# A change to a kernel

A Trainium2 kernel in Tile. Each change is traced through the code before it is run; then its result is given, and at the end why.

## The reference

~~~python
import math
import jax, jax.numpy as jnp
from jax import lax
import numpy as np
D_MODEL = 1024
BATCH = 1
SEQ = 1024
DEPTH = 2
N_A = DEPTH // 2
N_B = DEPTH - N_A
CHUNK = 128
D_GATE = D_MODEL
N_GROUPS = 8
GROUP_DIM = D_GATE // N_GROUPS
N_HEADS = 8
HEAD_DIM = 64
V_DIM = 2 * HEAD_DIM
QK_WIDTH = N_HEADS * 2 * HEAD_DIM
V_WIDTH = N_HEADS * V_DIM
Q_BLOCK = 128
D_FF = int(math.ceil(8 * D_MODEL / 3 / 256) * 256)
EPS = 1e-6
kernel_name = "yoco_gmlp_diffattn_alibi_swiglu"
def _alibi_slopes(n):
    return np.array([2.0 ** (-8.0 * (i + 1) / n) for i in range(n)], dtype=np.float32)
def _lambda_init(layer_idx):
    return 0.8 - 0.6 * math.exp(-0.3 * layer_idx)
def rms_norm(x, g):
    xf = x.astype(jnp.float32)
    y = xf * lax.rsqrt(jnp.mean(xf * xf, axis=-1, keepdims=True) + EPS)
    return (y * g.astype(jnp.float32)).astype(x.dtype)
def layer_norm_gain(x, g):
    xf = x.astype(jnp.float32)
    mu = jnp.mean(xf, axis=-1, keepdims=True)
    var = jnp.mean(jnp.square(xf - mu), axis=-1, keepdims=True)
    return ((xf - mu) * lax.rsqrt(var + EPS) * g.astype(jnp.float32)).astype(x.dtype)
def swiglu(h, w_gu, w_down):
    gu = h @ w_gu
    g, u = jnp.split(gu, 2, axis=-1)
    return (jax.nn.silu(g) * u) @ w_down
def gmlp_mixer(h, w_in, v_gain, w_sp, b_sp, w_out):
    B, S, _ = h.shape
    uv = jax.nn.gelu(h @ w_in)
    u, v = jnp.split(uv, 2, axis=-1)
    v = layer_norm_gain(v, v_gain)
    v = v.reshape(B, S // CHUNK, CHUNK, N_GROUPS, GROUP_DIM)
    causal = jnp.tril(jnp.ones((CHUNK, CHUNK), dtype=w_sp.dtype))
    z = jnp.einsum('gts,bcsgd->bctgd', w_sp * causal, v)
    z = z + b_sp.T[None, None, :, :, None]
    return (u * z.reshape(B, S, D_GATE)) @ w_out
def shared_kv(x, g, w_kv):
    B, S, _ = x.shape
    kv = rms_norm(x, g) @ w_kv
    k = kv[..., :QK_WIDTH].reshape(B, S, N_HEADS, 2, HEAD_DIM).transpose(0, 2, 3, 1, 4)
    v = kv[..., QK_WIDTH:].reshape(B, S, N_HEADS, V_DIM).transpose(0, 2, 1, 3)
    return k, v
def diff_attention(h, k, v, w_q, lam_vecs, subln, w_o, lambda_init):
    B, S, _ = h.shape
    n_blk = S // Q_BLOCK
    q = (h @ w_q).reshape(B, S, N_HEADS, 2, HEAD_DIM)
    q = q.reshape(B, n_blk, Q_BLOCK, N_HEADS, 2, HEAD_DIM).transpose(1, 0, 3, 4, 2, 5)
    lf = lam_vecs.astype(jnp.float32)
    lam = jnp.exp(jnp.sum(lf[0] * lf[1])) - jnp.exp(jnp.sum(lf[2] * lf[3])) + lambda_init
    slopes = jnp.asarray(_alibi_slopes(N_HEADS))
    scale = HEAD_DIM ** -0.5
    kf = k.astype(jnp.float32)
    vf = v.astype(jnp.float32)
    key_pos = jnp.arange(S, dtype=jnp.int32)
    def block(args):
        qb, bi = args
        q_pos = bi * Q_BLOCK + jnp.arange(Q_BLOCK, dtype=jnp.int32)
        dist = (q_pos[:, None] - key_pos[None, :]).astype(jnp.float32)
        bias = -slopes[:, None, None] * dist[None]
        s = jnp.einsum('bhitd,bhisd->bhits', qb.astype(jnp.float32), kf) * scale
        s = s + bias[None, :, None]
        s = jnp.where((dist >= 0)[None, None, None], s, -jnp.inf)
        p = jax.nn.softmax(s, axis=-1)
        a = p[:, :, 0] - lam * p[:, :, 1]
        return jnp.einsum('bhts,bhsd->bhtd', a, vf)
    o = lax.map(block, (q, jnp.arange(n_blk, dtype=jnp.int32)))
    o = o.transpose(1, 0, 3, 2, 4).reshape(B, S, N_HEADS, V_DIM).astype(h.dtype)
    o = rms_norm(o, subln) * (1.0 - lambda_init)
    return o.reshape(B, S, V_WIDTH) @ w_o
def setup_inputs(seed: int = 0) -> dict:
    key = jax.random.key(seed)
    ks = jax.random.split(key, 20)
    f32 = jnp.float32
    def w(k, shape, fan_in):
        return jax.random.normal(k, shape, f32) * (fan_in ** -0.5)
    def gain(k, shape):
        return 1.0 + 0.05 * jax.random.normal(k, shape, f32)
    return {
        "x": jax.random.normal(ks[0], (BATCH, SEQ, D_MODEL), f32),
        "a_norm": gain(ks[1], (N_A, D_MODEL)),
        "a_w_in": w(ks[2], (N_A, D_MODEL, 2 * D_GATE), D_MODEL),
        "a_v_norm": gain(ks[3], (N_A, D_GATE)),
        "a_w_sp": w(ks[4], (N_A, N_GROUPS, CHUNK, CHUNK), CHUNK),
        "a_b_sp": 1.0 + 0.1 * jax.random.normal(ks[5], (N_A, N_GROUPS, CHUNK), f32),
        "a_w_out": w(ks[6], (N_A, D_GATE, D_MODEL), D_GATE),
        "ffn_norm": gain(ks[7], (DEPTH, D_MODEL)),
        "ffn_w_gu": w(ks[8], (DEPTH, D_MODEL, 2 * D_FF), D_MODEL),
        "ffn_w_down": w(ks[9], (DEPTH, D_FF, D_MODEL), D_FF),
        "kv_norm": gain(ks[10], (D_MODEL,)),
        "kv_w": w(ks[11], (D_MODEL, QK_WIDTH + V_WIDTH), D_MODEL),
        "b_norm": gain(ks[12], (N_B, D_MODEL)),
        "b_w_q": w(ks[13], (N_B, D_MODEL, QK_WIDTH), D_MODEL),
        "b_lambda": 0.1 * jax.random.normal(ks[14], (N_B, 4, HEAD_DIM), f32),
        "b_subln": gain(ks[15], (N_B, V_DIM)),
        "b_w_o": w(ks[16], (N_B, V_WIDTH, D_MODEL), V_WIDTH),
        "final_norm": gain(ks[17], (D_MODEL,)),
    }
def reference(x, a_norm, a_w_in, a_v_norm, a_w_sp, a_b_sp, a_w_out, ffn_norm, ffn_w_gu, ffn_w_down,
              kv_norm, kv_w, b_norm, b_w_q, b_lambda, b_subln, b_w_o, final_norm):
    k = v = None
    for l in range(DEPTH):
        if l < N_A:
            x = x + gmlp_mixer(rms_norm(x, a_norm[l]), a_w_in[l], a_v_norm[l],
                               a_w_sp[l], a_b_sp[l], a_w_out[l])
        else:
            j = l - N_A
            if j == 0:
                k, v = shared_kv(x, kv_norm, kv_w)
            x = x + diff_attention(rms_norm(x, b_norm[j]), k, v, b_w_q[j], b_lambda[j],
                                   b_subln[j], b_w_o[j], _lambda_init(l))
        x = x + swiglu(rms_norm(x, ffn_norm[l]), ffn_w_gu[l], ffn_w_down[l])
    return rms_norm(x, final_norm)
_drawn_inputs = setup_inputs
def setup_inputs(seed=0):
    import zlib
    import numpy as np
    out = dict(_drawn_inputs(seed))
    spreads = {}
    factors = {'b_norm': 2.912}
    for name, (base, spread) in spreads.items():
        noise = np.random.default_rng([zlib.crc32(name.encode()), seed]).standard_normal(out[name].shape)
        drawn = base * np.exp(spread * noise) if base else spread * noise
        out[name] = __import__('jax').numpy.asarray(drawn.astype(out[name].dtype))
    for name, factor in factors.items():
        out[name] = (out[name] * factor).astype(out[name].dtype)
    return out
~~~

## The kernel

This version passes the check below. Parts that the changes do not touch are left out, as marked.

~~~python
import math
from contextlib import ExitStack, contextmanager, nullcontext
import concourse.bass as bass
import concourse.tile as tile
from concourse import mybir
from concourse.masks import make_identity
from concourse._compat import with_exitstack
F32 = mybir.dt.float32
F32R = mybir.dt.float32r
BF16 = mybir.dt.bfloat16
AF = mybir.ActivationFunctionType
ALU = mybir.AluOpType
PSUM = bass.MemoryType.PSUM
P = 128
D = 1024
S = 1024
KD = D // P
NT = S // P
FF = 2816
NF = FF // P
H = 8
EPS = 1e-6
BIG = 3.0e38
AHEAD = 700
MANUAL = {mybir.EngineType.PE}
LAM_INIT = 0.8 - 0.6 * math.exp(-0.3 * 1)
class Tensor:
    def __init__(self, tc, engine):
        self.tc, self.engine, self.kept = tc, engine, None
    def matmul(self, *args, **kw):
        return self._keep(self.engine.matmul(*args, **kw))
    def transpose(self, *args, **kw):
        return self._keep(self.engine.transpose(*args, **kw))
    def _keep(self, i):
        if self.kept is not None:
            self.kept.append(i.ins)
        return i
    @contextmanager
    def keep(self, store, name):
        before = self.kept
        if name:
            self.kept = store.setdefault(name, [])
        yield
        self.kept = before
    def order(self, store, names):
        line = [i for n in names for i in store[n]]
        info = mybir.DependencyInfo(mybir.DependencyClass.NoSync, mybir.DependencyReason.DATA)
        for a, b in zip(line, line[1:]):
            self.tc.add_manual_dep(b, a.name, info, reason="order of issue")
@with_exitstack
def trunk(ctx, tc, out, x, a_norm, w_in, gv, w_spT, b_sp, w_out, ffn_norm, w_gu, w_down,
          kv_norm, w_k, w_v, b_norm, w_q, b_lambda, b_subln, w_o, final_norm):
    nc = tc.nc
    V, A, G = nc.vector, nc.scalar, nc.gpsimd
    T = Tensor(tc, nc.tensor)
    def pool(stack, name, bufs=1, **kw):
        return stack.enter_context(tc.tile_pool(name=name, bufs=bufs, reuse_waits="tile", **kw))
    def right(stack, name, bufs=1):
        return pool(stack, name, bufs, side="right")
    const = ctx.enter_context(tc.tile_pool(name="const", bufs=1))
    sm = pool(ctx, "small", 4)
    xs = pool(ctx, "xs", 8)
    ident = const.tile([P, P], F32, name="ident")
    make_identity(nc, ident)
    mhalf = const.tile([P, 1], F32, name="mhalf")
    V.memset(mhalf, -0.5)
    junk = const.tile([P, D], BF16, name="junk")
    m8 = const.tile([P, NT], F32, name="m8")
    def col(ap, n, name):
        t = const.tile([P, n], F32, name=name)
        nc.sync.dma_start(out=t, in_=ap)
        return t
    def bcast(p, ap, name, n=D, **kw):
        t = p.tile([P, n], F32, name=name, **kw)
        nc.sync.dma_start(out=t, in_=ap.partition_broadcast(P))
        return t
    def new_x(src=None):
        ts = []
        for t in range(NT):
            ts.append(xs.tile([P, D], F32, name="x", tag="xs"))
            if src is not None:
                nc.sync.dma_start(out=ts[t], in_=src[t])
        return ts
    def rstd_of(ss, scale, name):
        m = sm.tile([P, 1], F32, name=name + "_m", tag="s_m")
        V.tensor_scalar(m, ss, scale, EPS, ALU.mult, ALU.add)
        r = sm.tile([P, 1], F32, name=name + "_r", tag="s_r")
        G.tensor_tensor(r, m, mhalf, op=ALU.pow)
        return r
    LEFT, REST = slice(0, 512), slice(512, 1024)
    def norm_first(x, c, t, gain=None, spill=None, late=False):
        if spill is not None:
            nc.sync.dma_start(out=spill[:, c], in_=x[:, c])
        ss = sm.tile([P, 1], F32, name="ss", tag="s_ss")
        A.activation(junk[:, c], x[:, c], AF.Square, accum_out=ss)
        m = m8[:, t:t + 1]
        V.tensor_scalar(m, ss, 1.0 / D, EPS, ALU.mult, ALU.add)
        if gain is not None and not late:
            G.tensor_tensor(x[:, c], x[:, c], gain[:, c], op=ALU.mult)
        return m
    marks = {}
    def norm_last(x, c, m1, gain=None, spill=None, late=False):
# ... lines 103 to 105 left out
        ss = sm.tile([P, 1], F32, name="ss", tag="s_ss")
        A.activation(junk[:, c], x[:, c], AF.Square, accum_out=ss)
        m = sm.tile([P, 1], F32, name="m2", tag="s_m")
        V.scalar_tensor_tensor(m, ss, 1.0 / D, m1, ALU.mult, ALU.add)
        r = sm.tile([P, 1], F32, name="r2", tag="s_r")
# ... lines 111 to 119 left out
    def split(hi, lo, src):
        A.copy(hi, src)
        V.tensor_tensor(lo, src, hi.bitcast(F32), op=ALU.subtract)
    def transpose4(trp, src):
        ps = trp.tile([P, 4, P], F32, name="tr")
        for k in range(4):
            T.transpose(ps[:, k], src[:, k * P:(k + 1) * P], ident)
        return ps
    def split_T(trp, src, hi, lo, t):
        c = slice((t % 4) * P, (t % 4) * P + P)
        for j in range(2):
            ps = transpose4(trp, src[:, j * 512:j * 512 + 512])
            split(hi[:, 4 * j:4 * j + 4, c], lo[:, 4 * j:4 * j + 4, c], ps)
    def new_hT(*pools):
        hi, lo = [], []
        for h in range(2):
            hp = pools[h % len(pools)]
            hi.append(hp.tile([P, KD, 512], F32R, name="hT_hi", tag="hT"))
            lo.append(hp.tile([P, KD, 512], F32R, name="hT_lo", tag="hT"))
        return hi, lo
    class Pieces:
        def __init__(self, raw_pool, raw_tag, w_pools, pattern):
            self.raw, self.raw_tag, self.w, self.pattern, self.n = raw_pool, raw_tag, w_pools, pattern, 0
        def __call__(self, ap, gain=None, raw=None):
            if raw is None:
                raw = self.raw.tile([P, 1024], F32, name="raw", tag=self.raw_tag)
# ... lines 146 to 148 left out
            hi = p.tile([P, 1024], F32R, name="w_hi")
            lo = p.tile([P, 1024], F32R, name="w_lo")
            if gain is None:
                split(hi, lo, raw)
            elif gain.shape[1] == 2:
                for k in range(2):
                    c = slice(k * 512, k * 512 + 512)
                    A.activation(hi[:, c], raw[:, c], AF.Copy, scale=gain[:, k:k + 1])
                    V.scalar_tensor_tensor(lo[:, c], raw[:, c], gain[:, k:k + 1], hi[:, c].bitcast(F32), ALU.mult, ALU.subtract)
            else:
                v = raw.rearrange("p (k c) -> p k c", c=P)
# ... lines 160 to 162 left out
    def mm3(ps, terms, name=None):
        n = len(terms)
        for i, ((ah, al), (bh, bl)) in enumerate(terms):
            with T.keep(line, name and name + (2 * i // n,)):
                T.matmul(ps, ah, bh, start=(i == 0), stop=False)
                T.matmul(ps, ah, bl, start=False, stop=False)
                T.matmul(ps, al, bh, start=False, stop=(i == n - 1))
    line = {}
    def proj_rows(mmp, hT, get_piece, ncb, post, name):
        hi, lo = hT
        for cb in range(ncb):
            ws = [get_piece(cb, kp) for kp in range(4)]
            for t in range(NT):
                h, c = t // 4, slice((t % 4) * P, (t % 4) * P + P)
                ps = mmp.tile([P, 512], F32, name="mm")
# ... lines 178 to 186 left out
    xscr = [tc.dram_tile([NT, P, D], F32, name=f"xscr{i}") for i in range(4)]
    ascr = [tc.dram_tile([NF, P, S], F32, name=f"ascr{i}") for i in range(2)]
    vscr = tc.dram_tile([H, P, NT, 2 * P], F32R, name="vscr")
    oscr = tc.dram_tile([2, P, H, S], F32R, name="oscr")
    def ffn_up(xt, layer, ascr, xscr):
        with ExitStack() as st:
            order = (("w1", "gain", "T4", "s", "S", "raw1", "raw0", "B11", "pad", "B21"), ("T3", "B22", "T2", "T1"))
            if layer:
                order = (("w1", "gain", "raw1", "raw0", "S", "B11", "T1", "T2", "B21"), ("T3", "B22", "T4", "s"))
            ps = {n: (pool, right)[side](st, f"g{n}{layer}", 2 if n in ("w1", "s") else 1) for side in range(2) for n in order[side]}
            w1, gp, op, sp, raw1, raw0 = (ps[n] for n in ("w1", "gain", "s", "S", "raw1", "raw0"))
            if "pad" in ps:
                ps["pad"].tile([P, 352], F32, name="pad")
            mmp = pool(st, f"gmm{layer}", 2, space=PSUM)
            trp = pool(st, f"gtr{layer}", 2, space=PSUM)
            hi, lo = {}, {}
            for n in ("B11", "B21", "T1", "T2", "B22", "T3", "T4"):
                p = ps[n]
                hi[n] = p.tile([P, 4, 512], F32R, name=n + "h")
                lo[n] = p.tile([P, 4, 512], F32R, name=n + "l")
            gb = bcast(gp, ffn_norm[layer], "gb")
            def put(n, t, src):
                c = slice((t % 4) * P, (t % 4) * P + P)
                with T.keep(line, (layer, n, t)):
                    ps = transpose4(trp, src)
                split(hi[n][:, :, c], lo[n][:, :, c], ps)
            left, rest = LEFT, REST
            sources = {
                "B11": lambda t: xt[t][:, left], "B21": lambda t: xt[t][:, rest], "B22": lambda t: xt[t][:, rest],
                "T1": lambda t: difference(V, xt[t - 4][:, left], xt[t][:, left], xt[t - 4][:, left]),
                "T2": lambda t: difference(V, xt[t - 4][:, left], xt[t][:, rest], xt[t - 4][:, left]),
                "T3": lambda t: xt[t][:, left], "T4": lambda t: xt[t - 4][:, rest]}
            def difference(engine, to, a, b):
                engine.tensor_tensor(to, a, b, op=ALU.subtract)
                return to
            with tc.high_priority(offset=AHEAD):
                for t in range(NT):
                    late = layer == 1 and t < 4
                    m1 = norm_first(xt[t], left, t, gb, xscr[t], late)
                    norm_last(xt[t], rest, m1, gb, xscr[t], late)
                    if t < 6:
                        for n in (("B11", "B21"), ("T1", "T2"))[t // 4]:
                            put(n, t, sources[n](t))
            n_w, n_raw = [0], [0]
            def weight(src):
                i = n_w[0]
                n_w[0] += 1
                if i < 8 or i % 7 < 2:
                    w = w1.tile([P, 2, 4, P], F32R, name="wg")
                else:
                    w = xs.tile([P, 2, 4, P], F32R, name="wg", tag="xs")
                split(w[:, 0], w[:, 1], src)
                return w
            def unit(j, gu, res):
                def product(ps, src, b, start):
                    w = weight(src)
                    for k in range(4):
                        with T.keep(line, (layer, j, gu, b, k // 2)):
                            T.matmul(ps, w[:, 0, k], hi[b][:, k], start=start and k == 0, stop=False, skip_group_check=not start)
                            T.matmul(ps, w[:, 0, k], lo[b][:, k], start=False, stop=False, skip_group_check=not start)
                            T.matmul(ps, w[:, 1, k], hi[b][:, k], start=False, stop=k == 3, skip_group_check=not start)
                raw = (raw1 if n_raw[0] % 2 else raw0).tile([P, 2, 2, 4, P], F32, name="graw")
                n_raw[0] += 1
                nc.sync.dma_start(out=raw.rearrange("p a b k c -> p (a b k c)"), in_=w_gu[layer, j, gu])
                a11, a12, a21, a22 = raw[:, 0, 0], raw[:, 0, 1], raw[:, 1, 0], raw[:, 1, 1]
                s = {n: sp.tile([P, 4, P], F32, name=n) for n in ("S1", "S2", "S3", "S4")}
                G.tensor_tensor(s["S1"], a21, a22, op=ALU.add)
                G.tensor_tensor(s["S2"], s["S1"], a11, op=ALU.subtract)
                G.tensor_tensor(s["S4"], a12, s["S2"], op=ALU.subtract)
                G.tensor_tensor(s["S3"], a11, a21, op=ALU.subtract)
                Z = mmp.tile([P, 512], F32, name="Z")
                Y = mmp.tile([P, 512], F32, name="Y")
                X = mmp.tile([P, 512], F32, name="X")
                def snap(name, src):
                    r = op.tile([P, 512], F32, name=f"{name}{gu}", bufs=2 - gu)
                    A.copy(r, src)
                    return r
                def second():
                    product(Y, a12, "B21", True)
                    V.tensor_tensor(c11, c11, Y, op=ALU.add)
                product(X, a11, "B11", True)
                c11 = snap("c11", X)
                if j == 0:
                    yield
                    second()
                    yield
                product(Z, s["S1"], "T1", True)
                c22 = snap("c22", Z)
                if j == 0:
                    yield
                product(X, s["S2"], "T2", False)
                c12 = snap("c12", X)
                if j:
                    second()
                else:
                    yield
                product(X, s["S3"], "T3", False)
                V.tensor_tensor(c22, c22, X, op=ALU.add)
                product(Z, s["S4"], "B22", False)
                V.tensor_tensor(c12, c12, Z, op=ALU.add)
                product(X, a22, "T4", False)
                res += [c11, c12, X, c22]
            def gate(g):
                c11, c12, X, c22 = g
                c21 = op.tile([P, 512], F32, name="c210")
                for c in (c11, c22, c12):
                    A.activation(c, c, AF.Silu)
                A.activation(c21, X, AF.Silu)
                return c11, c12, c21, c22
            def finish(j, g, u):
                c11, c12, c21, c22 = g
                d11, d12, X, d22 = u
                for c, d, ch, h in ((c11, d11, j, 0), (c22, d22, j + NF // 2, 1), (c12, d12, j, 1), (c21, X, j + NF // 2, 0)):
                    V.tensor_tensor(c, c, d, op=ALU.mult)
                    nc.sync.dma_start(out=ascr[ch, :, h * 512:h * 512 + 512], in_=c)
            g, u = [], []
            first = [unit(0, 0, g), unit(0, 1, u)]
            names = []
            for t in range(NT):
                for half in range(2):
                    names.append((f"x{layer}", 1, t, half))
                    if t > 1:
                        names.append((layer, (("B11", "B21"), ("T1", "T2"))[t > 5][half], t - 2))
            fills = iter((("T1", 6), ("T2", 6), ("B22", 4), ("T1", 7), ("B22", 5), ("T2", 7), ("T3", 4), ("B22", 6),
                          ("T3", 5), ("B22", 7), ("T3", 6), ("T4", 4), ("T3", 7), ("T4", 5), ("T4", 6), ("T4", 7)))
            for b in ("B11", "B21", "T1", "T2"):
                for gu in range(2):
                    next(first[gu])
                    for half in range(2):
                        names.append((layer, 0, gu, b, half))
                        n, t = next(fills)
                        with tc.high_priority(offset=AHEAD):
                            put(n, t, sources[n](t))
                        if n == "T2":
                            for tt in (4, 5, 6) if t == 6 else (7,):
                                p = xt[tt - 4]
                                difference(G, xt[tt][:, left], xt[tt][:, rest], xt[tt][:, left])
                                difference(G, p[:, rest], p[:, rest], p[:, left])
                        names.append((layer, n, t))
            T.order(line, names)
            for _ in first[0]:
                pass
            gg = gate(g)
            for _ in first[1]:
                pass
            finish(0, gg, u)
            for j in range(1, NF // 2):
                g, u = [], []
                for _ in unit(j, 0, g):
                    pass
                gg = gate(g)
                for _ in unit(j, 1, u):
                    pass
                finish(j, gg, u)
            T.order(line, [(layer, NF // 2 - 1, gu, b, half) for gu in range(2)
                           for b in ("B11", "T1", "T2", "B21", "T3", "B22", "T4") for half in range(2)])
    def ffn_down(layer, ascr, xscr, gain, spill, after):
        with ExitStack() as st:
            if layer:
                pool(st, f"dpad{layer}").tile([P, 1024], F32, name="pad")
            d23 = right(st, f"d23{layer}", 2)
            if layer:
                dz = right(st, f"dz{layer}")
                da = pool(st, f"da{layer}")
                db = pool(st, f"db{layer}")
                cp = pool(st, f"comb{layer}", 5)
            else:
                cp = right(st, f"comb{layer}", 5)
                db = right(st, f"db{layer}")
                da = right(st, f"da{layer}")
                dz = right(st, f"dz{layer}")
            psp = [pool(st, f"dps{i}{layer}", 1, space=PSUM) for i in range(2)]
            step_of, last_load = [0], [None]
            half = NF // 2
            def load(js):
                rs = []
                for _ in js:
                    p = (da, db, d23, d23, dz, da, db, dz, d23, d23, db)[step_of[0]]
                    step_of[0] += 1
                    rs.append(p.tile([P, 10, 512], F32, name="draw"))
                for part in range(2):
                    for r, j in zip(rs, js):
                        c, b = j + part * half, 4 * part
                        last_load[0] = nc.sync.dma_start(out=r[:, b:b + 4:2], in_=ascr[c].rearrange("p (h c) -> p h c", h=2))
                        nc.sync.dma_start(out=r[:, b + 1:b + 4:2], in_=w_down[layer, c].rearrange("p (h c) -> p h c", h=2))
                return rs
            def sums(r, which):
                A11, B11, A21, B12, A12, B21, A22, B22, S, T1 = (r[:, i] for i in range(10))
                if which == 0:
                    G.tensor_tensor(S, A21, A22, op=ALU.add)
                    V.tensor_tensor(T1, B12, B11, op=ALU.subtract)
                    G.tensor_tensor(A21, A11, A21, op=ALU.subtract)
                    G.tensor_tensor(B12, B22, B12, op=ALU.subtract)
                elif which == 1:
                    V.tensor_tensor(A11, S, A11, op=ALU.subtract)
                    V.tensor_tensor(B11, B22, T1, op=ALU.subtract)
                elif which == 2:
                    V.tensor_tensor(S, A12, A11, op=ALU.subtract)
                else:
                    G.tensor_tensor(B22, B21, B11, op=ALU.subtract)
            def product(ps, rs, pair, a_first, start, tile_outer=False):
                n = len(rs)
                ops = []
                for r in rs:
                    h = cp.tile([P, 2, 512], F32R, name="ch")
                    l = cp.tile([P, 2, 512], F32R, name="cl")
                    A.copy(h, r[:, pair:pair + 2])
                    V.tensor_tensor(l, r[:, pair:pair + 2], h.bitcast(F32), op=ALU.subtract)
                    ops.append((h, l))
                a, b = (0, 1) if a_first else (1, 0)
                order = [(i, m) for i in range(n) for m in range(4)]
                if tile_outer:
                    order = [(i, m) for m in range(4) for i in range(n)]
                for i, m in order:
                    h, l = ops[i]
                    c = slice(m * P, m * P + P)
                    with T.keep(line, tile_outer and ("down", layer, m)):
                        T.matmul(ps[m], h[:, a, c], h[:, b], start=start and i == 0, stop=False, skip_group_check=not start)
                        T.matmul(ps[m], h[:, a, c], l[:, b], start=False, stop=False, skip_group_check=not start)
                        T.matmul(ps[m], l[:, a, c], h[:, b], start=False, stop=i == n - 1, skip_group_check=not start)
            def add(ps, half, cb):
                for m in range(4):
                    d = xt[half * 4 + m][:, cb * 512:cb * 512 + 512]
                    V.tensor_tensor(d, d, ps[m], op=ALU.add)
            four = lambda p: [p.tile([P, 512], F32, name=f"d{m}") for m in range(4)]
            xt = None
            j0 = 0
            for g, n in enumerate((2, 3, 3, 3)):
                rs = load(range(j0, j0 + n))
                if xt is None:
                    with tc.issue_after(last_load[0].ins):
                        xt = new_x(xscr)
                j0 += n
                last = j0 == half
                px, pz = psp[g % 2], psp[1 - g % 2]
                X = four(px)
                product(X, rs, 0, True, True)
                add(X, 0, 0)
                Z = four(pz)
                for r in rs:
                    sums(r, 0)
                product(Z, rs, 8, True, True)
                add(Z, 1, 1)
                for r in rs:
                    sums(r, 1)
                product(X, rs, 0, True, False)
                add(X, 0, 1)
                for r in rs:
                    sums(r, 2)
                product(Z, rs, 7, False, False)
                add(Z, 0, 1)
                product(X, rs, 2, True, False)
                add(X, 1, 1)
                Y = four(pz)
                product(Y, rs, 4, True, True)
                add(Y, 0, 0)
                for r in rs:
                    sums(r, 3)
                if last:
                    m1 = [norm_first(xt[t], REST, t, gain, spill and spill[t]) for t in range(NT)]
                    for t in range(4):
                        norm_last(xt[t], LEFT, m1[t], gain, spill and spill[t])
                        after(xt, t)
                product(X, rs, 6, True, False, tile_outer=last)
                add(X, 1, 0)
                if last:
                    for t in range(4, 8):
                        norm_last(xt[t], LEFT, m1[t], gain, spill and spill[t])
                        after(xt, t)
            return xt
    with ExitStack() as front:
        hp = [right(front, f"hT{h}", 2) for h in (1, 0)][::-1]
        mmp = pool(front, "mm0", 4, space=PSUM)
        trp = pool(front, "tr0", 2, space=PSUM)
        hT = new_hT(*hp)
        gp = pool(front, "gmlp")
        wp = pool(front, "w0", 5)
        rawp = pool(front, "raw0", 4)
        piece = Pieces(rawp, "raw", [wp], (0,))
        uz = ([], [])
        with ExitStack() as st:
            tp = pool(st, "gtmp", 2)
            scp = pool(st, "sc0", 2, space=PSUM)
            in_order = (2, 3, 0, 1)
            def w_piece(cb, kp):
                return piece(w_in[in_order[cb], kp], ag[:, 2 * kp:2 * kp + 2])
            r8 = gp.tile([P, NT], F32, name="r8")
            first, xin = [], []
            for t in range(NT):
                xin.append(xs.tile([P, D], F32, name="x_in", tag="xs"))
                nc.sync.dma_start(out=xin[t], in_=x_v[t])
                split_T(trp, xin[t], hT[0][t // 4], hT[1][t // 4], t)
                if t == 0:
                    ag = col(a_norm, KD, "ag")
                if t < 2:
                    first += [w_piece(0, 2 * t), w_piece(0, 2 * t + 1)]
            for t in range(NT):
                ss = sm.tile([P, 1], F32, name="ss", tag="s_ss")
                A.activation(junk, xin[t], AF.Square, accum_out=ss)
                m = sm.tile([P, 1], F32, name="m0", tag="s_m")
                V.tensor_scalar(m, ss, 1.0 / D, EPS, ALU.mult, ALU.add)
                G.tensor_tensor(r8[:, t:t + 1], m, mhalf, op=ALU.pow)
            gvb = bcast(gp, gv, "gvb")
            bsp = col(b_sp, H, "bsp")
            wsp_raw = rawp.tile([P, 1024], F32, name="raw")
            nc.sync.dma_start(out=wsp_raw, in_=w_spT)
            for g in range(H):
                gs = slice(g * P, g * P + P)
                G.affine_select(out=wsp_raw[:, gs], in_=wsp_raw[:, gs], pattern=[[1, P]],
                                compare_op=ALU.is_ge, fill=0.0, base=0, channel_multiplier=-1)
            sp_h = gp.tile([P, 1024], F32R, name="sp_h")
            sp_l = gp.tile([P, 1024], F32R, name="sp_l")
            split(sp_h, sp_l, wsp_raw)
            e = new_x()
            def spatial(h):
                for g in range(H):
                    gs = slice(g * P, g * P + P)
                    vh = tp.tile([P, 4, P], F32R, name="vh")
                    vl = tp.tile([P, 4, P], F32R, name="vl")
                    for j in range(4):
                        split(vh[:, j], vl[:, j], e[4 * h + j][:, gs])
                    ps = scp.tile([P, 512], F32, name="sc")
                    mm3(ps, [((sp_h[:, gs], sp_l[:, gs]),
                              (vh.rearrange("p j c -> p (j c)"), vl.rearrange("p j c -> p (j c)")))])
                    for j in range(4):
                        A.activation(e[4 * h + j][:, gs], ps[:, j * P:(j + 1) * P], AF.Identity, bias=bsp[:, g:g + 1])
            def post_in(cb, t, ps):
                cs = slice((cb % 2) * 512, (cb % 2) * 512 + 512)
                if cb < 2:
                    A.activation(e[t][:, cs], ps, AF.Gelu_apprx_tanh, scale=r8[:, t:t + 1])
                    if cb == 1:
                        st6 = sm.tile([P, 2, 6], F32, name="st6")
                        for j in range(2):
                            V.bn_stats(st6[:, j], e[t][:, j * 512:(j + 1) * 512])
                        mv = sm.tile([P, 2], F32, name="mv")
                        V.bn_aggr(mv, st6)
                        r = rstd_of(mv[:, 1:2], 1.0, "ln")
                        V.tensor_scalar(e[t], e[t], mv[:, 0:1], r, ALU.subtract, ALU.mult)
                        G.tensor_tensor(e[t], e[t], gvb, op=ALU.mult)
                        if t % 4 == 3:
                            spatial(t // 4)
                else:
                    u = tp.tile([P, 512], F32, name="u")
                    A.activation(u, ps, AF.Gelu_apprx_tanh, scale=r8[:, t:t + 1])
                    V.tensor_tensor(e[t][:, cs], e[t][:, cs], u, op=ALU.mult)
                    if cb == 3 and t % 4 == 3:
                        for n in range(2):
                            uz[n].append(hp[t // 4].tile([P, KD, 512], F32R, name=f"uz{n}", tag="hT"))
                        for tt in range(t - 3, t + 1):
                            split_T(trp, e[tt], uz[0][tt // 4], uz[1][tt // 4], tt)
            proj_rows(mmp, hT, lambda cb, kp: w_piece(cb, kp) if cb else first[kp], 4, post_in, "in")
        def add_to(xt):
            def post(cb, t, ps):
                cs = slice(cb * 512, cb * 512 + 512)
                V.tensor_tensor(xt[t][:, cs], xt[t][:, cs], ps, op=ALU.add)
            return post
        xt = new_x(x_v)
        proj_rows(mmp, uz, lambda cb, kp: piece(w_out[cb, kp]), 2, add_to(xt), "x0")
    ffn_up(xt, 0, ascr[0], xscr[0])
    xt = ffn_down(0, ascr[0], xscr[0], None, xscr[1], lambda xt, t: None)
    with ExitStack() as mid:
        hp = (pool(mid, "hTa", 2), right(mid, "hTb", 2))
        wq_p = right(mid, "wqk", 4)
        kvg = col(kv_norm, KD, "kvg")
        bg = col(b_norm, KD, "bg")
        with ExitStack() as att:
            mmp = pool(att, "mm1", 2, space=PSUM)
            trp = pool(att, "tr1", 2, space=PSUM)
            scp = pool(att, "sc1", 3, space=PSUM)
            po_p = pool(att, "po", 1, space=PSUM)
            xn = new_hT(*hp)
            with ExitStack() as st:
                rawp = pool(st, "rawv", 3)
                piece = Pieces(rawp, "raw", [pool(st, "wva", 3), pool(st, "wvb", 3)], (0, 0, 0, 1, 1, 1))
                tp = pool(st, "kvtmp", 2)
                with tc.high_priority(offset=AHEAD // 2):
                    for t in range(NT):
                        with T.keep(line, ("xn", t)):
                            split_T(trp, xt[t], xn[0][t // 4], xn[1][t // 4], t)
                def post_v(cb, t, ps):
                    vt = tp.tile([P, 4, 2, P], F32R, name="vt")
                    split(vt[:, :, 0], vt[:, :, 1], ps.rearrange("p (h c) -> p h c", c=P))
                    for j in range(4):
                        G.dma_start(out=vscr[cb * 4 + j, :, t, :], in_=vt[:, j].rearrange("p a c -> p (a c)"))
                def v_piece(cb, kp):
                    with tc.issue_after(marks["spill"]) if cb else nullcontext():
                        return piece(w_v[cb, kp], kvg[:, 2 * kp:2 * kp + 2])
                proj_rows(mmp, xn, v_piece, 2, post_v, "v")
                T.order(line, [("down", 0, 0), ("down", 0, 1), ("xn", 0), ("down", 0, 2), ("xn", 1), ("down", 0, 3),
                               ("v", 0, 0, 0), ("xn", 2), ("v", 0, 0, 1), ("xn", 3), ("v", 0, 1, 0), ("xn", 4), ("v", 0, 1, 1),
                               ("xn", 5), ("v", 0, 2, 0), ("v", 0, 2, 1), ("xn", 6), ("v", 0, 3, 0), ("v", 0, 3, 1),
                               ("xn", 7), ("v", 0, 4, 0)])
            kp_ = pool(att, "k", 2)
            qp = pool(att, "q", 2)
            ep = pool(att, "e", 2)
            atp = pool(att, "aT", 3)
            op = pool(att, "o", 2)
            piece = Pieces(xs, "xs", [wq_p], (0,))
            lam4 = ep.tile([P, 512], F32, name="E00", bufs=2)
            G.dma_start(out=lam4[:, :256], in_=b_lambda.partition_broadcast(P))
            ls = const.tile([P, 2], F32, name="ls")
            for j in range(2):
                V.tensor_tensor_reduce(out=lam4[:, 256:320], in0=lam4[:, j * 128:j * 128 + 64], in1=lam4[:, j * 128 + 64:j * 128 + 128],
                                       scale=1.0, scalar=0.0, op0=ALU.mult, op1=ALU.add, accum_out=ls[:, j:j + 1])
            le = const.tile([P, 2], F32, name="le")
            A.activation(le, ls, AF.Exp)
            nlam = const.tile([P, 1], F32, name="nlam")
            V.tensor_tensor(nlam, le[:, 1:2], le[:, 0:1], op=ALU.subtract)
            V.tensor_scalar(nlam, nlam, -LAM_INIT, None, ALU.add)
            sub = col(b_subln, 1, "sub")
            subg = const.tile([P, 1], F32, name="subg")
            V.tensor_scalar(subg, sub, 1.0 - LAM_INIT, None, ALU.mult)
            def proj_stream():
                for h in range(H):
                    K = [kp_.tile([P, S], F32R, name=f"K{m}") for m in range(2)]
                    Vt = kp_.tile([P, NT, 2 * P], F32R, name="Vt")
                    nc.gpsimd.dma_start(out=Vt, in_=vscr[h])
                    Q = []
                    heads.append((K, Vt, Q))
                    for part in range(4):
                        half, kind = part // 2, part % 2
                        hs = slice(half * 512, half * 512 + 512)
                        wh, wl = get_w(h, kind)
                        ps = mmp.tile([P, 512], F32, name="mm")
                        for k in range(KD):
                            ks = slice(k * P, (k + 1) * P)
                            T.matmul(ps, wh[:, ks], xn[0][half][:, k], start=(k == 0), stop=False)
                            T.matmul(ps, wh[:, ks], xn[1][half][:, k], start=False, stop=False)
                            T.matmul(ps, wl[:, ks], xn[0][half][:, k], start=False, stop=(k == KD - 1))
                            if k < KD - 1:
                                yield
                        q = [qp.tile([P, 2, 512], F32R, name=f"Q{m}") for m in range(2)] if kind else None
                        for m in range(2):
                            own, oth = slice(m * 64, m * 64 + 64), slice(64 - m * 64, 128 - m * 64)
                            if not kind:
                                A.copy(K[m][own, hs], ps[own])
                                V.tensor_tensor(K[m][oth, hs], ps[own], K[m][own, hs].bitcast(F32), op=ALU.subtract)
                            else:
                                A.activation(q[m][own, 0], ps[own], AF.Copy, scale=0.125)
                                V.scalar_tensor_tensor(q[m][own, 1], ps[own], 0.125, q[m][own, 0].bitcast(F32), ALU.mult, ALU.subtract)
                                if h < H - 1:
                                    G.dma_start(out=q[m][oth], in_=q[m][own])
                                else:
                                    A.activation(q[m][oth, 0], ps[own], AF.Copy, scale=0.125)
                                    V.scalar_tensor_tensor(q[m][oth, 1], ps[own], 0.125, q[m][own, 0].bitcast(F32), ALU.mult, ALU.subtract)
                        if kind:
                            Q.append(q)
                        yield
            heads, weights = [], {}
            def get_w(h, kind):
                if h < H and (h, kind) not in weights:
                    src, g = ((w_k, kvg), (w_q, bg))[kind]
                    with tc.issue_after(marks["spill"]):
                        weights[h, kind] = piece(src[h], g)
                return weights.get((h, kind))
# ... lines 642 to 644 left out
            def bias_of(h):
                if biases[h] is None:
                    bias = xs.tile([P, S], F32, name="bias", tag="xs")
# ... lines 648 to 657 left out
            class Block:
                shared = {}
                def __init__(self, h, qb):
                    self.h, self.qb, self.half, self.qq = h, qb, qb // 4, qb % 4
                    self.L = (qb + 1) * P
                    self.E = [None, None]
                    if self.qq == 0:
                        Block.shared[h, self.half] = (op.tile([P, 4, P], F32, name="on"), sm.tile([P, 4], F32, name="s0"),
                                                      sm.tile([P, 4], F32, name="so"))
                    self.on4, self.s0, self.so = Block.shared[h, self.half]
                def scores(self, m):
                    K, _, Q = heads[self.h]
# ... lines 670 to 672 left out
                    if L <= 512:
                        cuts = [(0, L)]
                    elif L == 640:
                        cuts = [(0, 384), (384, 640)]
                    else:
                        cuts = [(0, 512), (512, L)]
                    if m == 0:
                        self.s1 = sm.tile([P, 1], F32, name="s1", tag="s_s1")
                    acc = self.s1 if m else self.s0[:, qq:qq + 1]
                    if self.half:
                        Em = xs.tile([P, S], F32, name="E", tag="xs")
                    else:
                        Em = ep.tile([P, 512], F32, name=f"E{m}0")
                    nm = None
                    for a, b in cuts:
                        n = max(b - a, 256)
                        ps = scp.tile([P, 512], F32, name="sc")
                        T.matmul(ps[:, :n], Q[self.half][m][:, 0, qs], K[m][:, a:a + n], start=True, stop=False)
                        T.matmul(ps[:, :n], Q[self.half][m][:, 1, qs], K[m][:, a:a + n], start=False, stop=True)
                        nm2 = sm.tile([P, 1], F32, name="nm", tag="s_nm")
# ... lines 693 to 698 left out
                def combine(self):
                    L, qq, E = self.L, self.qq, self.E
                    cc = sm.tile([P, 1], F32, name="cc", tag="s_cc")
                    V.reciprocal(self.s1, self.s1)
                    V.scalar_tensor_tensor(cc, self.s0[:, qq:qq + 1], nlam, self.s1, ALU.mult, ALU.mult)
                    V.scalar_tensor_tensor(E[0][:, :L], E[1][:, :L], cc, E[0][:, :L], ALU.mult, ALU.add)
                def transposes(self):
                    self.aT = []
                    nblk = self.qb + 1
                    for j in range(0, nblk, 4):
                        nb = min(4, nblk - j)
                        ps = trp.tile([P, 512], F32, name="tr")
                        for k in range(nb):
                            T.transpose(ps[:, k * P:(k + 1) * P], self.E[0][:, (j + k) * P:(j + k + 1) * P], ident)
                        ah = atp.tile([P, 512], F32R, name="aT_hi")
                        al = atp.tile([P, 512], F32R, name="aT_lo")
                        n = nb * P
                        A.copy(ah[:, :n], ps[:, :n])
                        V.tensor_tensor(al[:, :n], ps[:, :n], ah[:, :n].bitcast(F32), op=ALU.subtract)
                        self.aT.append((ah, al, nb))
                def values(self):
                    Vt = heads[self.h][1]
                    po = po_p.tile([P, 512], F32, name="po")
# ... lines 722 to 731 left out
                def norm(self):
                    on4, s0, so = self.on4, self.s0, self.so
                    e2 = sm.tile([P, 4], F32, name="e2")
                    V.scalar_tensor_tensor(e2, s0, EPS, s0, ALU.mult, ALU.mult)
                    V.scalar_tensor_tensor(e2, so, 1.0 / P, e2, ALU.mult, ALU.add)
                    r = sm.tile([P, 4], F32, name="r4")
                    G.tensor_tensor(r, e2, mhalf.broadcast_to([P, 4]), op=ALU.pow)
                    for qq in range(4):
                        A.activation(on4[:, qq], on4[:, qq], AF.Copy, scale=r[:, qq:qq + 1])
                def output(self, direct=None):
                    oT = trp.tile([P, 512], F32, name="tr")
# ... lines 743 to 747 left out
                    else:
                        oh = self.on4.rearrange("p a b -> p (a b)").bitcast(F32R)
                        ol = op.tile([P, 512], F32R, name="ol", bufs=1)
                    A.activation(oh, oT, AF.Copy, scale=subg)
                    V.scalar_tensor_tensor(ol, oT, subg, oh.bitcast(F32), ALU.mult, ALU.subtract)
                    if self.h < H - 1:
                        G.dma_start(out=oscr[0, :, self.h, hs], in_=oh)
                        G.dma_start(out=oscr[1, :, self.h, hs], in_=ol)
            o_a, o_b = [], []
            def out_terms(o, ws, t):
                c = slice(t * P, t * P + P)
                r = []
                for hh in range(4):
                    wh, wl = ws[hh // 2]
                    cs = slice((hh % 2) * 512, (hh % 2) * 512 + 512)
                    r.append(((o[0][:, hh, c], o[1][:, hh, c]), (wh[:, cs], wl[:, cs])))
                return r
            def out_stream():
                xa = [kp_.tile([P, 2, 512], F32, name=f"xa{m}", tag=f"K{m}") for m in range(2)]
                n = 0
                for cb in range(2):
                    cs = slice(cb * 512, cb * 512 + 512)
                    for t in range(NT):
# ... lines 771 to 773 left out
                        ps = mmp.tile([P, 512], F32, name="mm")
# ... lines 775 to 786 left out
            def fill(n, h):
                for _ in range(n):
                    next(tail if h == H - 1 else stream, None)
            per_slot = (2, 3, 3, 4, 4, 5, 6, 5)
            tail_slot = (6, 6, 7, 8, 8, 9, 10, 10)
            with tc.manual_schedule(engines=MANUAL):
# ... lines 793 to 802 left out
                for i, (h, qb) in enumerate(blocks):
                    if (h, qb) in ((H - 2, 2), (H - 2, 6)):
                        wo_a[0].append(piece(w_o[0, qb // 4]))
                    if (h, qb) == (H - 2, 5):
                        for n in range(2):
                            o_a.append(hp[0].tile([P, 4, S], F32R, name=f"oa{n}", tag="hT"))
                        for n in range(8):
                            G.dma_start(out=o_a[n % 2][:, n // 2], in_=oscr[n % 2, :, n // 2])
                    if (h, qb) == (H - 1, 0):
                        for n in range(2):
                            o_b.append(hp[1].tile([P, 4, S], F32R, name=f"ob{n}", tag="hT"))
# ... lines 814 to 851 left out
            for cb in range(2):
                raw = kp_.tile([P, 2, 1024], F32, name="wo_raw", tag="Vt")
                for kp in range(2):
                    ws.append(piece(w_o[cb, kp + 2], raw=raw[:, kp]))
            for t in range(NT):
                for cb in range(2):
                    cs = slice(cb * 512, cb * 512 + 512)
                    ps = mmp.tile([P, 512], F32, name="mm")
# ... lines 860 to 868 left out
    def rows(w):
        n = w.shape[1] // 512
        return w.reshape(4, 2, P, n, 512).transpose(3, 0, 2, 1, 4).reshape(n, 4, P, 1024)
    def cols(w):
        n = w.shape[1] // P
        return w.reshape(KD, P, n, P).transpose(2, 1, 0, 3).reshape(n, P, 1024)
# ... lines 875 to 888 left out
def kernel(**inputs):
    import concourse.bacc as bacc
    from concourse.bass_utils import run_bass_kernel_spmd
    arrays = _layout(inputs)
    nc = bacc.Bacc("TRN2", target_bir_lowering=False, num_devices=1)
    aps = {n: nc.dram_tensor("in_" + n, a.shape, mybir.dt.from_np(a.dtype), kind="ExternalInput").ap()
           for n, a in arrays.items()}
    out = nc.dram_tensor("out_y", (S, D), F32, kind="ExternalOutput").ap()
    with tile.TileContext(nc, schedule_with_timeline_sim=True) as tc:
        trunk(tc, out, **aps)
    r = run_bass_kernel_spmd(nc, [{"in_" + n: a for n, a in arrays.items()}], core_ids=[0])
    return r.results[0]["out_y"].reshape(1, S, D)
~~~

## The check

Each version is built for the chip and then run in the instruction-level simulator with its race detector on. The run must end, and the outputs must be finite and agree with the reference within bounds. A version can fail by a data race, a semaphore race, a deadlock, NaN or inf, wrong values, a read of memory that it has not written, or a refusal by the build. The simulator fills memory that was never written with NaN and refuses most reads of bytes that still belong to an earlier tile. Tile gives a tile its slot at its first write; tiles of one tag take their slots in the order in which the code first writes them, while other ready work may be reordered; a deadlock over slots is found when the kernel is built. The race detector takes semaphore waits and drains, with what follows from them, as order. Queue order serves between TensorE's matmuls and transposes, except in the row-tile case below; on another engine it does not order a compute instruction's write after an earlier compute instruction's read, whatever the distance. It also counts as data races, when nothing orders them, two engines on one PSUM bank and 32-partition quadrant, reads included; two matmuls from different row tiles of one tiling mode into one bank and quadrant; and two Pool instructions in which different Q7 cores both read or both write the same 16 partitions, the cores being counted from each operand's start partition. A wait on an engine's compute instruction covers its earlier compute instructions. Most reads of SBUF or PSUM bytes last written under another tensor's name are refused, padding included.

## Change 1, to the kernel above

~~~diff
--- before.py
+++ after.py
@@ -374,7 +374,8 @@
                 A11, B11, A21, B12, A12, B21, A22, B22, S, T1 = (r[:, i] for i in range(10))
                 if which == 0:
                     G.tensor_tensor(S, A21, A22, op=ALU.add)
-                    V.tensor_tensor(T1, B12, B11, op=ALU.subtract)
+                    G.tensor_tensor(T1, B12, B11, op=ALU.subtract)
+                elif which == 4:
                     G.tensor_tensor(A21, A11, A21, op=ALU.subtract)
                     G.tensor_tensor(B12, B22, B12, op=ALU.subtract)
                 elif which == 1:
@@ -429,6 +430,8 @@
                 add(Z, 1, 1)
                 for r in rs:
                     sums(r, 1)
+                for r in rs:
+                    sums(r, 4)
                 product(X, rs, 0, True, False)
                 add(X, 0, 1)
                 for r in rs:
~~~

### Trace

1. Hunks in order.
 - Hunk 1a, `sums`, `which == 0`: the `T1` difference (r index 9 from 3 and 1) moves from `V` to `G`.
 - Hunk 1b: a new branch `elif which == 4` takes over `A21 = A11 - A21` (index 2 from 0 and 2) and `B12 = B22 - B12` (index 3 from 7 and 3).
 - Hunk 2, group loop: `sums(r, 4)` runs for every r after the `sums(r, 1)` loop and before `product(X, rs, 0, True, False)`. No pool, tag, shape, PSUM tile or hand-written semaphore changes.

2. Contents of r after `load`. For part 0, `r[:, 0:4:2]` takes the two halves of `ascr[j]` into indices 0 and 2 (A11, A21), and `r[:, 1:4:2]` takes `w_down` into 1 and 3 (B11, B12). For part 1, indices 4 and 6 get A12 and A22, and 5 and 7 get B21 and B22. Indices 8 and 9 (S, T1) are written only by `sums`.

3. Is `T1` on GpSimd legal and ordered? Inputs and output are F32 SBUF slices of [128, 512], all starting at partition 0. The Trainium skill's GPSIMD page bars that engine from PSUM only, and lists the elementwise add as ordinary though slower. Its neighbour is the S addition, which writes index 8 and reads 2 and 4, while T1 reads 1 and 3 and writes 9: disjoint. Each Q7 core handles the same 16 partitions in both instructions. Readers are `product(Z, rs, 8, True, True)` through `A.copy(h, r[:, 8:10])` and its `V` subtract, plus `B11 = B22 - T1` on `V`. Those are tile accesses, whose cross-engine dependencies are tracked. Closed.

4. Does every value needed by product 8 exist on the first group (n = 2)? `sums(r, 0)` for both r still writes S and T1 before `product(Z, rs, 8, ...)`. A21 and B12 are not in pair 8. Closed.

5. Does a reader of pair 2 come before the new place? Pair 2 is `product(X, rs, 2, True, False)`, which follows the which-4, pair-0 and pair-7 work. Pair 7 is `r[:, 7:9]`, B22 and S. So the delayed writes land before their reader in program order. No never-written bytes appear.

6. Do the operands of the delayed lines still hold their old values? B12 first: `B12 = B22 - B12` reads B22 and B12. B22 is first changed by `sums(r, 3)` near the end, and `which == 1` writes only A11 and B11. B12 therefore comes out as before.

7. A21: `G.tensor_tensor(A21, A11, A21, op=ALU.subtract)` reads A11. The branch that now runs before it contains `V.tensor_tensor(A11, S, A11, op=ALU.subtract)`. Program order makes `G` read the new A11, and the dependency tracking enforces exactly that order.
 - Before the change: A21' = A11 - A21.
 - After it: A11' = A21 + A22 - A11, then A21' = A11' - A21 = A22 - A11.
 - With A11 = 1, A21 = 2, A12 = 3, A22 = 5: the old result is -1; now A11' = 6 and A21' = 4.

8. Does that value reach the output? In group 0, `product(X, rs, 2, True, False)` splits A21' into `ch`/`cl` and multiplies it by B12' = B22 - B12, adding into the four X tiles. Then `add(X, 1, 1)` adds X to rows `xt[4..7]`, columns 512 to 1023. X goes on into pair 6 and `add(X, 1, 0)`, columns 0 to 511. The intended term is (A11 - A21)(B22 - B12); nothing later removes (A22 - A11)(B22 - B12) in its place. Groups 1, 2 and the last repeat it with n = 3, so all 11 steps are wrong.

9. How large is the error? Per step it is (A11' - A11) times (B22 - B12), that is (A21 + A22 - 2·A11)(B22 - B12). The A blocks are different token and channel parts of silu(g)·u, and the B blocks are different random weights, so the difference is of the size of the FFN contribution itself, not a rounding residue. It enters the residual of tokens 512 to 1023 in layer 0 and again in layer 1. The final norm rescales but does not cancel it. The values stay finite: only additions and subtractions of ordinary numbers changed.

10. Could something fail earlier? The `G` write of A21 follows the S reader of the same slice on one engine over equal partitions, with the `V` write of A11 (which waits on S) between them. `B12` is rewritten after T1 read it, and `B11 = B22 - T1` and the A11 wait lie between. No slot is requested, so no new slot cycle arises.

11. Forecast: no ordering or build fault is found. The certain fault on every schedule is the A21 subtraction reading the already replaced A11, giving A22 - A11, finite and far from the reference.

Verdict before the run: it gives wrong values (chance of passing: 2 in 100).

### Result

The version gave wrong values.

~~~text
output 0 (1, 1024, 1024): relative error 6.999e-01 (under 2e-2 is asked for); farthest at (0, 907, 997): -2.186112880706787 for 2.681400775909424
~~~

## Trying a fix

Step 7 found it: the relative error 6.999e-01 on output 0, farthest at (0, 907, 997), is its replaced `A11`, and row 907 lies in step 9's tokens 512 to 1023. The repair runs the `which == 4` lines before `sums(r, 1)`, still after product 8.

~~~diff
--- before.py
+++ after.py
@@ -430,7 +430,7 @@
                 add(Z, 1, 1)
                 for r in rs:
+                    sums(r, 4)
+                for r in rs:
                     sums(r, 1)
-                for r in rs:
-                    sums(r, 4)
                 product(X, rs, 0, True, False)
                 add(X, 0, 1)
~~~

`A21 = A11 - A21` now reads the loaded `A11`, after `S` took the old `A21`; `B12` still follows `T1`. Both stay delayed past `product(Z, rs, 8, True, True)`. The new risk is that the `V` write of `A11` must wait for the `G` read of it, an order across engines that Tile tracks, as it did in the passing version. No tile or slot is added, so a deadlock or a hidden second fault looks unlikely. Chance of passing: 95 in 100.

The patched version passed the check.

The run confirms that the patched version agrees with the reference and raises no race; it was not run on a chip. The patch cures the fault: `G` reads the loaded `A11`, and of the change only the place of `sums(r, 1)` ahead of the delayed differences is given up, so the `V` write of `A11` again waits for the `G` read. Moving the `A21` line alone would also do, since `which == 1` writes neither operand of the `B12` line.

## Why change 1 failed

The rule is the code's arithmetic in program order: an in-place update must come after every read that needs the old value. The tracked dependency between engines keeps whichever order is written, so it cannot reveal a wrong one. The original kernel was protected by having the `A21` line in `which == 0`, before `which == 1` changes `A11`. A chip would compute the same wrong term.

The trace in hindsight. The forecast was right. Step 7 decided it, and its numbers recount (old -1, A11' = 2 + 5 - 1 = 6, A21' = 6 - 2 = 4). Step 9's difference, A21 + A22 - 2·A11, also recounts, as do the 11 steps of 2 + 3 + 3 + 3. Step 3 has a false index: the S addition reads 2 and 6, since A22 is index 6 and index 4 is A12; T1 still reads 1 and 3 and writes 9, so what the two write stays apart from what the other touches. Step 9 judged the size of the error without a figure, and the failing run bears its judgement out. Steps 3 and 10, which found no ordering fault, fit a run that reached the comparison. The patched version passed with T1 still on `G` and both differences still after product 8, so no second fault was hidden there. Step 9's account of layer 1 and of the final norm rests partly on left-out lines.

To carry over. When in-place updates are split or moved between stages, list for each moved line the operands it reads and the one it writes, and check against every line it passes that neither now needs a value that the other has already overwritten or has not yet written, since dependency tracking enforces the written order, right or wrong.
